# A change to a kernel

A Trainium2 kernel in raw Bass. Each change is traced through the code before it is run; then its result is given, and at the end why.

## The inputs

From the reference program:

~~~python
D_MODEL = 1024
BATCH = 1
SEQ = 512
DEPTH = 1
HEAD_DIM = 64
ATTN_WIDTH = D_MODEL // 2
N_ATTN_HEADS = ATTN_WIDTH // HEAD_DIM
N_KV_HEADS = 2
KV_WIDTH = N_KV_HEADS * HEAD_DIM
WINDOW = 128
BLOCK = 128
ROPE_THETA = 500000.0
ROTARY_DIM = HEAD_DIM // 4
POOL_WINDOWS = (2, 4, 8, 16)
N_POOL_GROUPS = len(POOL_WINDOWS)
POOL_WIDTH = D_MODEL // 2
POOL_GROUP_WIDTH = POOL_WIDTH // N_POOL_GROUPS
MIX_WIDTH = ATTN_WIDTH + POOL_WIDTH
IN_WIDTH = ATTN_WIDTH + 2 * KV_WIDTH + POOL_WIDTH
D_FF = 2816
EPS = 1e-6
DEPTH_2 = 2
CHUNK = 64
ROPE_THETA_2 = 10000.0
A_Q_HEADS = (D_MODEL // 2) // HEAD_DIM
A_KV_HEADS = A_Q_HEADS // 4
A_WINDOW = 128
A_PREV_CHUNKS = A_WINDOW // CHUNK
B_KEY_DIM = 128
B_VAL_DIM = 128
B_HEADS = (D_MODEL // 2) // B_VAL_DIM
B_BLOCK = 32
C_HEADS = D_MODEL // HEAD_DIM
C_PREV_CHUNKS = 8
REL_CLIP = 128
CONV_WIDTH = 3
A_Q_DIM = A_Q_HEADS * HEAD_DIM
A_KV_DIM = A_KV_HEADS * HEAD_DIM
B_QK_DIM = B_HEADS * B_KEY_DIM
B_V_DIM = B_HEADS * B_VAL_DIM
def setup_inputs(seed=0):
    out = dict(first_inputs(seed))
    for name, value in second_inputs(seed + 1).items():
        if name != "x":
            out[name + "_2"] = value
    return out
def setup_inputs(seed=0):
    import zlib
    import numpy as np
    out = dict(_drawn_inputs(seed))
    spreads = {}
    factors = {'sink_logits': 64.0, 'even_sinks_2': 64.0, 'hgrn_norm_w_2': 7.749, 'ffn_conv_b_2': 3.335}
    for name, (base, spread) in spreads.items():
        noise = np.random.default_rng([zlib.crc32(name.encode()), seed]).standard_normal(out[name].shape)
        drawn = base * np.exp(spread * noise) if base else spread * noise
        out[name] = jnp.asarray(drawn.astype(out[name].dtype))
    for name, factor in factors.items():
        out[name] = (out[name] * factor).astype(out[name].dtype)
    return out
~~~

## The kernel

This version passes the check below. Parts that the changes do not touch are left out, as marked.

~~~python
import concourse.bass as bass
import numpy as np
from concourse import mybir
from contextlib import ExitStack
F32 = mybir.dt.float32
F32R = mybir.dt.float32r
U32 = mybir.dt.uint32
U16 = mybir.dt.uint16
ALU = mybir.AluOpType
ACT = mybir.ActivationFunctionType
P = 128
T = 512
D = 1024
KD = D // P
F = 2816
KF = F // P
# ... lines 17 to 25 left out
PAIR = 2 * KD * P
# ... lines 27 to 31 left out
SEVEN = ("up1", "up2")
PLAIN = 6
QUAD = KD // 2 * P
XQ = KD // 2 * HALF
TAIL = 516
_VECS = [
    ("ffn1_norm", KD), ("mix_norm", KD), ("ffn2_norm", KD), ("final_norm", KD), ("norm_w_2", 8 * KD),
    ("ffn_conv_w_2", 2 * 3 * KF), ("ffn_conv_b_2", 2 * KF), ("pool_scale", 4), ("hgrn_norm_w_2", 4),
# ... lines 40 to 57 left out
STAGES = [
    Stage("up1", "in", KF, KF, "silu"), Stage("down1", "down", 2 * KD, KD, "add"),
    Stage("in1", "in", 5, 10, "weave"), Stage("out1", "in", KD // 2, 2 * KD, "weave_add", first=4),
    Stage("up2", "in", KF, KF, "silu"), Stage("down2", "down", 2 * KD, KD, "add"),
    Stage("in2", "in", 11, 22, "weave"), Stage("out2", "in", KD // 2, 2 * KD, "weave_hold", first=4),
    Stage("up3", "in", KF, KF, "conv"), Stage("down3", "down", 2 * KD, KD, "hold"),
    Stage("in3", "in", 12, 16, "stream", lead=64), Stage("out3", "in", KD // 2, 2 * KD, "split", first=4),
    Stage("up4", "in", KF, KF, "conv"), Stage("down4", "down", 2 * KD, KD, "hold"),
# ... lines 66 to 69 left out
    _s.q0, _s.g0, _s.p0 = _q, _g, _p
# ... lines 71 to 107 left out
def wait(eng, sem, count):
    if not isinstance(count, int) or count > 0:
        eng.wait_ge(sem, count)
# ... lines 111 to 116 left out
def repeat(eng, n, body, first=0, last=0):
# ... lines 118 to 129 left out
def build(nc, x_t, vecs, weights, mixer_consts, pool_tab, small_consts, pool_w, sinks, rel_bias, out_t, scratch, skew, stop=None):
# ... lines 131 to 133 left out
    with ExitStack() as ctx:
        base = nc.sbuf_base
        place = [(base + 31) // 32 * 32]
        ROOM = T * 4
# ... lines 138 to 146 left out
        act = new("act", 2 * KF * T, F32R)
# ... lines 148 to 150 left out
        raw = new("raw", 2 * PAIR)
        w_hi = new("w_hi", 2 * PAIR, F32R)
        w_lo = new("w_lo", 2 * PAIR, F32R)
# ... lines 154 to 182 left out
        act32 = at("act32", [P, KF * T], F32, act_at)
        w_sum = at("w_sum", [P, 3 * QUAD], F32, act_at + 22 * ROOM)
# ... lines 185 to 188 left out
        open_hi = at("open_hi", [P, PAIR], F32R, act_at + 8 * ROOM)
        open_lo = at("open_lo", [P, PAIR], F32R, act_at + 12 * ROOM)
# ... lines 191 to 221 left out
        raw_landed = [sem(f"raw_landed{k}") for k in range(2)]
# ... lines 223 to 336 left out
        w_summed = sem("w_summed")
        w_sum_hi_ready, w_sum_lo_ready = sem("w_sum_hi_ready"), sem("w_sum_lo_ready")
# ... lines 339 to 348 left out
        def pool_gpsimd(eng):
            for g, w in enumerate(POOL_WINDOWS):
# ... lines 351 to 354 left out
                wait(eng, pool_diff, g)
# ... lines 356 to 443 left out
        def pair_load_act(eng, step):
# ... lines 445 to 449 left out
            eng.dma_start(raw[:, q % 2 * PAIR:(q % 2 + 1) * PAIR], weights[st.name][q - st.q0]).then_inc(raw_landed[q % 2], 16)
# ... lines 451 to 474 left out
        def slot_dve(eng, i, link, between=lambda: None):
# ... lines 476 to 676 left out
        def rope_sp(sp, a, j):
# ... lines 678 to 681 left out
            wait(sp, g_rope_read, r)
# ... lines 683 to 907 left out
        def wait_act(eng, sem, count):
# ... lines 909 to 911 left out
            wait(eng, sem, count)
        def piece_of(q, p):
            n = PAIR_TILES[q] * P // 4
            return slice(q % 2 * PAIR + p * n, q % 2 * PAIR + (p + 1) * n)
# ... lines 916 to 928 left out
        def k_piece(t, q, p):
            own = t[:, q % 2 * PAIR:(q % 2 + 1) * PAIR].rearrange("p (a k) -> p a k", a=2)
            return own[:, :, p * PAIR // 8:(p + 1) * PAIR // 8]
        def open_piece(t, p):
            return t[:, :].rearrange("p (a k) -> p a k", a=2)[:, :, p * PAIR // 8:(p + 1) * PAIR // 8]
# ... lines 934 to 942 left out
        def last_part(t, q, part):
            n = LAST_TILES[1] * P // 2
            return t[:, q % 2 * PAIR + part * n:q % 2 * PAIR + (part + 1) * n]
        def tile_half(t, q, j):
            return t[:, q % 2 * PAIR + j * KD * P:q % 2 * PAIR + (j + 1) * KD * P]
        FREED = (31, 22, 23, 24, 25, 28, 26, 29, 27, 30)
        def act_hi(name, f):
            return FREED[f] if name in ("down1", "down2") and f < len(FREED) else KF + f if name in ("down1", "down2") else f
        def act_lo(name, f):
            return (16 + f) % KF if name in ("down1", "down2") else KF + f
        def own_act(f):
            return chunk(act32, (16 + f) % KF)
# ... lines 955 to 958 left out
        def quad(t, n, count=1):
            return t[:, n * QUAD:(n + count) * QUAD]
# ... lines 961 to 964 left out
        def seven_index(st, f):
            return SEVEN.index(st.name) * (KF - PLAIN) + f - PLAIN
# ... lines 967 to 969 left out
        def first_piece(t, j):
            w = KD * P // X_LOADS
            return t[:, 0:PAIR].rearrange("p (a k) -> p a k", a=2)[:, :, j * w:(j + 1) * w]
        @block.sync
        def _(sp):
            for st in stages:
                src = weights[st.name]
                def load(i, s, st=st, src=src):
                    per = 2 if st.kind == "in" else 4
                    slot = (st.q0 + s) % 2
                    wait(sp, lo_rounded, st.q0 + s - 1 + per * i)
                    if st.kind == "in":
                        n = PAIR
# ... lines 983 to 989 left out
                    if st.q0 == 0 and s == 0 and isinstance(i, int) and i == 0:
                        w = KD * T // X_LOADS
                        for j in range(X_LOADS):
                            done = raw_landed[0] if j == X_LOADS - 1 else first_landed[j]
                            sp.dma_start(first_piece(raw, j), first_piece(a, j)).then_inc(done, 16)
# ... lines 995 to 1000 left out
                    sp.dma_start(raw[:, slot * PAIR:slot * PAIR + n], a).then_inc(raw_landed[slot], 16)
# ... lines 1002 to 1048 left out
        def _(pe):
# ... lines 1050 to 1065 left out
            def product(b, hi, lo, rhs_hi, rhs_lo, start, stop, more=False):
                own = bank(b) if isinstance(b, int) else b
                pe.matmul(own, hi, rhs_hi, start=start, stop=False, skip_group_check=more)
                pe.matmul(own, hi, rhs_lo, start=False, stop=False, skip_group_check=more)
                return pe.matmul(own, lo, rhs_hi, start=False, stop=stop, skip_group_check=more)
# ... lines 1071 to 1098 left out
            def last_tile_pe(st):
                n, q = DOWNS.index(st.name), st.q0 + 2 * KD - 2
                b = 2 * ((st.g0 + KD - 1) % 2)
                for hf in range(2):
                    for f in range(KF):
# ... lines 1104 to 1112 left out
                        last = product(bank(b + hf)[:, cols(hf)], tile_of(w_hi, slot, t), tile_of(w_lo, slot, t),
                                       half_chunk(act, act_hi(st.name, f), hf), half_chunk(act, act_lo(st.name, f), hf),
                                       f == 0, f == KF - 1)
                        if hf == 1 and f == LAST_TILES[0] - 1:
                            last.then_inc(pair_done, 1)
                        if f == KF - 1:
# ... lines 1119 to 1207 left out
            def value_product(st, pair, kk, n):
                q, k, first = st.q0 + pair, 4 * (pair % 2) + kk, 2 * ((st.g0 + 1) % 2)
                b = ((6, 7, 2 - first, 3 - first), (first, first + 1, 5, 6))[pair // 2][n]
                at_ = q % 2 * PAIR + kk * T
# ... lines 1212 to 1269 left out
            def tile_of(w, slot, t):
                return w[:, slot * PAIR + t * P:slot * PAIR + (t + 1) * P]
# ... lines 1272 to 1308 left out
            def seven_pe(st, f):
                n, q = seven_index(st, f), st.q0 + f
# ... lines 1311 to 1317 left out
                def quarter(own, blocks, c, start):
                    for k in range(KD // 2):
                        x_hi = xq[:, c * XQ + k * HALF:c * XQ + (k + 1) * HALF]
                        x_lo = xq[:, (7 + c) * XQ + k * HALF:(7 + c) * XQ + (k + 1) * HALF]
                        last = product(own, *blocks[k], x_hi, x_lo, start and k == 0, k == KD // 2 - 1, more=not start)
# ... lines 1323 to 1325 left out
                if f == PLAIN:
                    pe.wait_ge(xq_ready, SEVEN.index(st.name) + 1)
# ... lines 1328 to 1330 left out
                pe.wait_ge(w_sum_lo_ready, 3 * n + 1)
# ... lines 1332 to 1334 left out
                pe.wait_ge(w_sum_lo_ready, 3 * n + 2)
                quarter(ra, of_sum(1), 5, False).then_inc(seven_done, 1)
                pe.wait_ge(seven_kept, 3 * n + 3)
                pe.wait_ge(w_sum_lo_ready, 3 * n + 3)
# ... lines 1339 to 1399 left out
            for st in stages:
# ... lines 1401 to 1410 left out
                elif st.kind == "in":
# ... lines 1412 to 1416 left out
                    def body(i, u=2, st=st, r_hi=r_hi, r_lo=r_lo, ready=ready, mixed=mixed, stats_at=stats_at, halves=halves):
                        for s in range(u):
# ... lines 1419 to 1427 left out
                            if not begins and not second and not follows:
                                wait(pe, lo_rounded, st.q0 + s + 1 + 2 * i)
                            if not (isinstance(i, int) and i < 2 and s == 0 and not mixed):
                                wait(pe, evacuated, st.g0 + s - 1 + 2 * i)
                            elif i:
                                pe.wait_ge(evacuated, st.g0)
                            for k in range(KD):
# ... lines 1435 to 1450 left out
                                if s == 0:
                                    wait(pe, ready[0], ready[1] + k + 1)
# ... lines 1453 to 1462 left out
                    if st.name in SEVEN:
                        for i in range(PLAIN // 2):
                            body(i)
                        for f in range(PLAIN, KF):
# ... lines 1467 to 1471 left out
                else:
                    a0 = KF * ("down1", "down2", "down3", "down4").index(st.name)
                    late = st.name in ("down1", "down2")
                    def body(i, st=st, a0=a0, late=late):
                        for mm in range(2):
# ... lines 1477 to 1480 left out
                            wait(pe, evacuated, st.g0 + mm - 1 + 2 * i)
                            f = 0
                            for half in range(2):
                                s = 2 * mm + half
                                slot = (st.q0 + s) % 2
                                wait(pe, lo_rounded, st.q0 + s + 1 + 4 * i)
                                if mm == 0 and not late:
                                    wait(pe, act_ready, a0 + sum(HALF_TILES[:half + 1]))
                                for t in range(HALF_TILES[half]):
                                    if late and mm == 0 and isinstance(i, int) and i == 0:
                                        pe.wait_ge(act_ready, a0 + f + 1)
                                    last = product(b, tile_of(w_hi, slot, t), tile_of(w_lo, slot, t),
                                                   chunk(act, act_hi(st.name, f)), chunk(act, act_lo(st.name, f)), f == 0, f == KF - 1)
# ... lines 1494 to 1496 left out
        def round_weights(eng, q, i, per):
            slot = q % 2
            wait(eng, raw_landed[slot], 16 * (q // 2 + 1) + 8 * per * i)
            wait(eng, pair_done, q - 1 + per * i)
            n = PAIR_TILES[q] * P
            w = slice(slot * PAIR, slot * PAIR + n)
            eng.activation(w_hi[:, w], raw[:, w], ACT.Copy).then_inc(hi_rounded, 1)
        def round_piece(eng, piece):
            if piece:
                q, p = piece
                if p == 0:
                    eng.wait_ge(raw_landed[q % 2], 16 * (q // 2 + 1))
                    eng.wait_ge(pair_done, q - 1)
                w = piece_of(q, p)
                eng.activation(w_hi[:, w], raw[:, w], ACT.Copy).then_inc(hi_piece, 1)
        def rest_piece(eng, piece):
            if piece:
# ... lines 1514 to 1516 left out
                ins = eng.tensor_tensor(w_lo[:, w], raw[:, w], w_hi[:, w].bitcast(F32), ALU.subtract)
                if p == 3:
                    ins.then_inc(lo_rounded, 1)
        def rest_weights(eng, q, i, per):
            slot = q % 2
            wait(eng, hi_rounded, whole_rounds(q) + per * i)
            n = PAIR_TILES[q] * P
            w = slice(slot * PAIR, slot * PAIR + n)
            eng.tensor_tensor(w_lo[:, w], raw[:, w], w_hi[:, w].bitcast(F32), ALU.subtract).then_inc(lo_rounded, 1)
# ... lines 1526 to 1528 left out
        def add_square(eng, r, m, parity):
            wait(eng, sq_ready, KD * r + m + 1)
            wait(eng, ssum_ready, KD * r + m)
# ... lines 1532 to 1543 left out
        def rest_x(eng, n, m, col):
            wait(eng, x_hi_ready, KD * n + m + 1)
# ... lines 1546 to 1548 left out
        def _(eng):
            def root(r):
                wait(eng, ms_ready, r + 1)
# ... lines 1552 to 1580 left out
            def break_out_act(st, bar):
                q = st.q0 + st.pairs
                for m in range(KD):
                    if m < 3:
                        round_piece(eng, (q - 1, m + 1))
                    elif m < 7:
                        if m == 3:
                            eng.wait_ge(raw_landed[q % 2], 16 * (q // 2 + 1))
                        eng.activation(open_piece(open_hi, m - 3), k_piece(raw, q, m - 3), ACT.Copy)\
# ... lines 1590 to 1597 left out
            def next_weights_piece(st, q, p):
                if p == 0:
                    eng.wait_ge(raw_landed[(q + 1) % 2], 16 * ((q + 1) // 2 + 1))
                    eng.wait_ge(pair_done, q)
                eng.activation(next_piece(w_hi, st, q + 1, p), next_piece(raw, st, q + 1, p), ACT.Copy)\
# ... lines 1603 to 1649 left out
            def break_act(st, bar):
                q = st.q0 + st.pairs
                eng.wait_ge(raw_landed[(q - 1) % 2], 16 * ((q - 1) // 2 + 1))
                eng.wait_ge(pair_done, q - 2)
                for part in range(2):
                    eng.activation(last_part(w_hi, q - 1, part), last_part(raw, q - 1, part), ACT.Copy)\
# ... lines 1656 to 1659 left out
                if not ends:
                    eng.wait_ge(raw_landed[q % 2], 16 * (q // 2 + 1))
                    eng.activation(tile_half(w_hi, q, 1), tile_half(raw, q, 1), ACT.Copy).then_inc(tile1_hi, 1)
# ... lines 1663 to 1672 left out
                eng.activation(tile_half(w_hi, q, 0), tile_half(raw, q, 0), ACT.Copy).then_inc(hi_rounded, 1)
                (value_chunks_act if st.name == "down3" else chunks_act)(st, bar, q)
            def silu(f, f0):
                eng.wait_ge(gate_ready, f0 + 1 + f)
                wait(eng, prod_ready, f0 + f)
                eng.activation(gated[:, :], gate[:, :], ACT.Silu).then_inc(gated_ready, 1)
            def round_pair_summed(st, f):
                n, q = seven_index(st, f), st.q0 + f
                eng.wait_ge(w_summed, 4 * n + 2)
                eng.wait_ge(pair_done, q - 1)
                w = slice(q % 2 * PAIR, (q % 2 + 1) * PAIR)
                eng.activation(w_hi[:, w], raw[:, w], ACT.Copy).then_inc(hi_rounded, 1)
            def round_sum(st, f, c):
                n = seven_index(st, f)
                eng.wait_ge(w_summed, 4 * n + (3, 4, 4)[c])
                if n:
                    eng.wait_ge(seven_done, 6 * (n - 1) + (3, 5, 6)[c])
                eng.activation(quad(w_sum_hi, c), quad(w_sum, c), ACT.Copy).then_inc(w_sum_hi_ready, 1)
# ... lines 1691 to 1693 left out
            def round_act(st, f, f0):
                a, name = SEVEN.index(st.name), ("down1", "down2")[SEVEN.index(st.name)]
                last = (KF - PLAIN) * (a + 1) - 1
                if f < 4:
                    eng.wait_ge(w_sum_lo_ready, 3 * (last + 1))
                elif f < 10:
                    eng.wait_ge(seven_done, 6 * last + (3, 5, 6)[(f - 4) // 2])
                else:
                    eng.wait_ge(pair_done, st.q0 + KF)
                eng.wait_ge(prod_ready, f0 + f + 1)
                eng.activation(chunk(act, act_hi(name, f)), own_act(f), ACT.Copy).then_inc(prod_hi, 1)
            def seven_act(st, f, f0):
                nxt, a = f + 1, SEVEN.index(st.name)
                if f < PLAIN:
                    if 0 < f < PLAIN - 2:
                        round_weights(eng, st.q0 + f + 2, 0, 0)
                    if f == PLAIN - 2:
                        round_pair_summed(st, PLAIN)
                        for c in range(3):
                            round_sum(st, PLAIN, c)
# ... lines 1714 to 1720 left out
                n = seven_index(st, f)
                ra, rb, _ = seven_banks(st, f)
                more = nxt < KF
                wait(eng, fourth_ready, n)
                keep(prod[:, 0:HALF], ra, 6 * n + 1)
                if more:
                    round_pair_summed(st, nxt)
                else:
                    round_weights(eng, st.q0 + KF, 0, 0)
# ... lines 1730 to 1733 left out
                if more:
                    round_sum(st, nxt, 0)
# ... lines 1736 to 1738 left out
                if more:
                    round_sum(st, nxt, 1)
                    round_sum(st, nxt, 2)
# ... lines 1742 to 1745 left out
                if not more:
                    round_weights(eng, st.q0 + KF + 1, 0, 0)
                    for j in range(8, KF):
# ... lines 1749 to 1753 left out
            for j in range(X_LOADS):
                last = j == X_LOADS - 1
                eng.wait_ge(raw_landed[0] if last else first_landed[j], 16)
                eng.activation(first_piece(w_hi, j), first_piece(raw, j), ACT.Copy).then_inc(hi_rounded if last else first_hi, 1)
# ... lines 1758 to 1760 left out
            eng.wait_ge(raw_landed[1], 16)
            for p in range(4):
                eng.activation(k_piece(w_hi, 1, p), k_piece(raw, 1, p), ACT.Copy).then_inc(hi_rounded if p == 3 else second_hi, 1)
            for m in range(KD):
                square_apart(eng, 0, m)
            for st in stages:
# ... lines 1767 to 1836 left out
                f0 = KF * ("up1", "up2", "up3", "up4").index(st.name) if st.name.startswith("up") else 0
# ... lines 1838 to 1851 left out
                def pair_step(i, s, per, st=st, f0=f0):
                    f = s + 2 * i
                    if st.evac in ("silu", "conv"):
                        next_weights(i, s, per)
                        wait(eng, gate_ready, f0 + 1 + f)
# ... lines 1857 to 1875 left out
                if st.name in SEVEN:
                    for f in range(KF):
# ... lines 1878 to 1897 left out
        def _(eng):
# ... lines 1899 to 1903 left out
            def inverse(r):
                wait(eng, std_ready, r + 1)
                eng.reciprocal(inv4, std4).then_inc(inv_ready, 1)
                wait(eng, spread, r + 1)
# ... lines 1908 to 1988 left out
            def opening_rest(st, q, p):
# ... lines 1990 to 1993 left out
                ins = eng.tensor_tensor(open_piece(open_lo, p), k_piece(raw, q, p), open_piece(open_hi, p).bitcast(F32), ALU.subtract)
# ... lines 1995 to 2025 left out
            def next_rest(st, q, p):
# ... lines 2027 to 2030 left out
                eng.tensor_tensor(next_piece(w_lo, st, q + 1, p), next_piece(raw, st, q + 1, p),
                                  next_piece(w_hi, st, q + 1, p).bitcast(F32), ALU.subtract)\
                    .then_inc(lo_rounded if p == 3 else next_lo, 1)
            def value_chunks_dve(st, bar, q):
                order = tiles_in_order(st)
                for i in range(len(order) + 2):
# ... lines 2037 to 2042 left out
                    if i == 1:
                        eng.wait_ge(hi_rounded, whole_rounds(q))
                        eng.tensor_tensor(tile_half(w_lo, q, 0), tile_half(raw, q, 0), tile_half(w_hi, q, 0).bitcast(F32),
                                          ALU.subtract).then_inc(lo_rounded, 1)
                    if i == 4:
                        evacuate_half(st, 1)
                    if 2 <= i < 6:
                        hf, m = order[i - 2]
                        rest_x_half(st, bar, m, hf)
                    if i == 5:
                        inverse_half(st, 1)
                    if i in (11, 13, 15, 17):
                        next_rest(st, q, (i - 11) // 2)
            def second_half_dve(st, bar, q):
                for m in range(1, KD + 2):
                    if m < KD:
                        scale_half(st, bar, m, 1)
                    if m >= 2:
                        rest_x_half(st, bar, m - 2, 1)
                half = KD * T // 2
                for p in range(4):
                    next_rest(st, q, p)
                    if p == 1:
                        eng.wait_ge(sq_ready, KD * (bar["stat"] + 1))
                    if p in (1, 2):
                        link(eng.tensor_tensor(squares[:, 0:half], squares[:, 0:half], squares[:, half:2 * half], ALU.add))
                        half //= 2
                eng.tensor_tensor(ssum[:, :], squares[:, 0:T], squares[:, T:2 * T], ALU.add).then_inc(ssum_ready, KD)
            def break_dve(st, bar):
                q, n = st.q0 + st.pairs, DOWNS.index(st.name)
                eng.wait_ge(last_hi, n + 1)
                eng.tensor_tensor(last_part(w_lo, q - 1, 0), last_part(raw, q - 1, 0), last_part(w_hi, q - 1, 0).bitcast(F32),
                                  ALU.subtract).then_inc(last_lo, 1)
                eng.wait_ge(pair_done, q - 2)
                own = bank(2 * ((st.g0 + KD - 2) % 2))
                if st.evac == "add":
                    to = chunk(h, KD - 2)
                    eng.scalar_tensor_tensor(to, own, st.factor, to, ALU.mult, ALU.add).then_inc(evacuated, 1)
                else:
                    eng.tensor_copy(chunk(y, KD - 2), own).then_inc(evacuated, 1)
                eng.wait_ge(hi_rounded, whole_rounds(q - 1))
                eng.tensor_tensor(last_part(w_lo, q - 1, 1), last_part(raw, q - 1, 1), last_part(w_hi, q - 1, 1).bitcast(F32),
                                  ALU.subtract).then_inc(lo_rounded, 1)
                add_square(eng, st.stat, KD - 2, 0)
                ends = bar["x_index"] is None
                if not ends:
                    eng.wait_ge(tile1_hi, n + 1)
                    link(eng.tensor_tensor(tile_half(w_lo, q, 1), tile_half(raw, q, 1), tile_half(w_hi, q, 1).bitcast(F32), ALU.subtract))
                evacuate_half(st, 0)
                inverse_half(st, 0)
                if ends:
                    for m in range(KD):
                        if m == KD - 2:
                            evacuate_half(st, 1)
                        scale_half(st, bar, m, 0)
                    inverse_half(st, 1)
                    for m in range(KD):
                        scale_half(st, bar, m, 1)
                    return
                if st.name == "down3":
                    value_chunks_dve(st, bar, q)
                    return
                for m in range(KD + 2):
                    if m < KD:
                        scale_half(st, bar, m, 0)
                    if m == 1:
                        eng.wait_ge(hi_rounded, whole_rounds(q))
                        eng.tensor_tensor(tile_half(w_lo, q, 0), tile_half(raw, q, 0), tile_half(w_hi, q, 0).bitcast(F32),
                                          ALU.subtract).then_inc(lo_rounded, 1)
                    if m == 4:
                        evacuate_half(st, 1)
                    if m == KD - 1:
                        inverse_half(st, 1)
                    if m == KD + 1:
                        scale_half(st, bar, 0, 1)
# ... lines 2118 to 2136 stand in the diff
                    .then_inc(w_sum_lo_ready, 1)
            def rest_act(st, f, f0):
                name = ("down1", "down2")[SEVEN.index(st.name)]
                eng.wait_ge(prod_hi, f0 + f + 1)
                eng.tensor_tensor(chunk(act, act_lo(name, f)), own_act(f), chunk(act, act_hi(name, f)).bitcast(F32), ALU.subtract)\
                    .then_inc(act_ready, 1)
            def gated_product(st, f, f0):
                eng.wait_ge(gated_ready, f0 + f + 1)
                if f < PLAIN:
                    eng.wait_ge(evacuated, st.g0 + f + 1)
                    eng.tensor_tensor(own_act(f), gated[:, :], up[:, :], ALU.mult).then_inc(prod_ready, 1)
                    return
                ra, _, _ = seven_banks(st, f)
                eng.wait_ge(pair_done, st.q0 + f + 1)
                eng.scalar_tensor_tensor(own_act(f)[:, 0:HALF], ra, -1.0, gated[:, 0:HALF], ALU.mult, ALU.mult).then_inc(evacuated, 1)
                eng.wait_ge(fourth_ready, seven_index(st, f) + 1)
                eng.scalar_tensor_tensor(own_act(f)[:, HALF:T], up[:, HALF:T], -1.0, gated[:, HALF:T], ALU.mult, ALU.mult)\
                    .then_inc(prod_ready, 1)
            def scaled_quarters(st):
                for k in range(KD):
                    own = chunk(h, k).rearrange("p (a t) -> p a t", a=2)
                    by = rstd[:, :].rearrange("p (a t) -> p a t", a=2)
                    c, j = 2 * (k // 4), k % 4
                    to = xq32[:, xq_lo_at(c, 2)].rearrange("p (a k t) -> p a k t", a=2, k=KD // 2)[:, :, j, :]
                    ins = eng.scalar_tensor_tensor(to, own, column(vec, COL[("ffn1_norm", "ffn2_norm")[SEVEN.index(st.name)]] + k), by,
                                                   ALU.mult, ALU.mult)
                link(ins)
            def sum_quarters(st):
                x11, x21, x12, x22, s2, s1, s4 = (xq32[:, xq_lo_at(c)] for c in range(7))
                link(eng.tensor_tensor(s1, x22, x21, ALU.subtract))
                link(eng.scalar_tensor_tensor(s2, s1, -1.0, x11, ALU.mult, ALU.subtract))
                eng.tensor_tensor(x21, x11, x21, ALU.subtract)
                eng.scalar_tensor_tensor(s4, x12, -1.0, s2, ALU.mult, ALU.subtract).then_inc(xq_sum, 1)
            def rest_quarters(st):
                a = SEVEN.index(st.name)
                for j, c in enumerate((0, 2, 4, 6)):
                    count = min(2, 7 - c)
                    eng.wait_ge(xq_hi_ready, 4 * a + j + 1)
                    ins = eng.tensor_tensor(xq[:, xq_lo_at(c, count)], xq32[:, xq_lo_at(c, count)],
                                            xq[:, xq_hi_at(c, count)].bitcast(F32), ALU.subtract)
                ins.then_inc(xq_ready, 1)
            def seven_dve(st, f, f0):
                if f < PLAIN:
                    b = 5 if f == 0 else 2 * ((st.g0 + f) % 2)
                    eng.wait_ge(pair_done, st.q0 + f + 1)
                    eng.tensor_tensor(gate[:, :], bank(b), rstd[:, :], ALU.mult).then_inc(gate_ready, 1)
                    wait(eng, prod_ready, f0 + f)
                    eng.tensor_tensor(up[:, :], bank(b + 1), rstd[:, :], ALU.mult).then_inc(evacuated, 1)
# ... lines 2185 to 2191 stand in the diff
                    gated_product(st, f, f0)
                    if f == 1:
                        scaled_quarters(st)
                        sum_quarters(st)
                    if f == 3:
                        rest_quarters(st)
                    return
                n, nxt = seven_index(st, f), f + 1
                ra, rb, rc = seven_banks(st, f)
# ... lines 2201 to 2208 stand in the diff
                rest_weights(eng, st.q0 + nxt, 0, 0)
                if more:
                    rest_sum(st, nxt, 0)
                else:
                    for j in range(3):
                        rest_act(st, j, f0)
                eng.wait_ge(seven_kept, 3 * n + 3)
                eng.wait_ge(seven_done, 6 * n + 5)
                wait(eng, prod_ready, f0 + f)
                eng.tensor_tensor(up[:, HALF:T], ra, prod[:, HALF:T], ALU.add).then_inc(fourth_ready, 1)
                if more:
                    rest_sum(st, nxt, 1)
                else:
                    for j in range(3, 6):
                        rest_act(st, j, f0)
                eng.wait_ge(seven_done, 6 * n + 6)
                eng.tensor_tensor(gate[:, HALF:T], rb, up[:, 0:HALF], ALU.add).then_inc(gate_ready, 1)
                if more:
                    rest_sum(st, nxt, 2)
            def seven_last_dve(st, f0):
                gated_product(st, KF - 1, f0)
                for j in range(6, 8):
                    rest_act(st, j, f0)
                rest_weights(eng, st.q0 + KF + 1, 0, 0)
                for j in range(8, KF):
                    rest_act(st, j, f0)
            eng.memset(sq[:, 0:2 * P], 0.0).then_inc(warm_clear, 1)
            eng.memset(lbs[:, :], EPS)
            link(eng.memset(shifted[:, 0:2], 0.0))
            for j in range(X_LOADS):
                last = j == X_LOADS - 1
                if last:
                    eng.wait_ge(hi_rounded, 1)
                else:
                    eng.wait_ge(first_hi, j + 1)
                eng.tensor_tensor(first_piece(w_lo, j), first_piece(raw, j), first_piece(w_hi, j).bitcast(F32), ALU.subtract)\
                    .then_inc(lo_rounded if last else first_lo, 1)
                for m in range(j * KD // X_LOADS, (j + 1) * KD // X_LOADS):
                    rest_x(eng, 0, m, COL["ffn1_norm"])
            for p in range(4):
                if p < 3:
                    eng.wait_ge(second_hi, p + 1)
                else:
                    eng.wait_ge(hi_rounded, whole_rounds(1))
                eng.tensor_tensor(k_piece(w_lo, 1, p), k_piece(raw, 1, p), k_piece(w_hi, 1, p).bitcast(F32), ALU.subtract)\
                    .then_inc(lo_rounded if p == 3 else second_lo, 1)
            sum_squares(eng, 0, link)
            for st in stages:
                if st.name in IN:
                    a = IN.index(st.name)
                    end = KD * st.groups
                    if a:
                        hgrn_begin_dve(eng, link)
                    for g in range(1, end + 1):
                        if a and g == 26:
                            eng.wait_ge(std_ready, st.stat + 1)
                            eng.reciprocal(inv4, std4).then_inc(inv_ready, 1)
                        if g == (8, 31)[a]:
                            if a == 0:
                                eng.wait_ge(std_ready, st.stat + 1)
                                eng.reciprocal(inv4, std4).then_inc(inv_ready, 1)
                                eng.wait_ge(sink_landed, 16)
                                link(eng.tensor_scalar(neg_sink, sink_col, -1.0, None, ALU.mult))
                                eng.memset(gate[:, :], 1.0)
                                eng.wait_ge(pair_done, st.q0)
                                link(eng.memset(csum[:, 0:PAD + 1], 0.0))
                            eng.wait_ge(spread, st.stat + 1)
                            eng.tensor_copy(rstd[:, :], bank(STATS_BANK)).then_inc(rstd_ready, 1)
                            eng.wait_ge(rstd_ready, (2, 4)[a])
                        if a and g == 34:
                            hgrn_clear_dve(eng, link)
                        if g % KD == 0 and (a == 0 or g >= 4 * KD):
                            for j in (0, 1, 2, 3) if a and g == 4 * KD else (g // KD - 1,):
                                wait_tile(eng, st, j)
                                b = {2: TURN_BANK, 3: TURN_BANK + 1, 4: 3}.get(j if a else 0, 2 * ((st.g0 + j) % 2))
                                eng.tensor_tensor(tile_at(a, j), bank(b), rstd[:, :], ALU.mult).then_inc(evacuated, 1)
                                if a == 0 and j in (0, 1, 3):
                                    eng.wait_ge(evacuated, st.g0 + j + 1)
# ... lines 2287 to 2381 left out
                f0 = KF * ("up1", "up2", "up3", "up4").index(st.name) if st.name.startswith("up") else 0
                conv0 = KF * (st.name == "up4")
# ... lines 2384 to 2398 left out
                def pair_step(i, s, per, st=st, f0=f0, conv0=conv0, layer=layer):
                    f = s + 2 * i
                    b = 2 * ((st.g0 + s) % 2) if st.kind == "in" else 2 * ((st.g0 + s // 2) % 2)
                    if isinstance(i, int) and i == 0 and s == 0 and st.evac in ("silu", "conv"):
                        b = 5
                    done = st.q0 + s + 1 + per * i
                    if st.evac in ("silu", "conv"):
                        wait(eng, pair_done, done)
                        if st.evac == "silu":
                            eng.tensor_tensor(gate[:, :], bank(b), rstd[:, :], ALU.mult).then_inc(gate_ready, 1)
                            eng.tensor_tensor(up[:, :], bank(b + 1), rstd[:, :], ALU.mult).then_inc(evacuated, 1)
                        else:
                            eng.tensor_tensor(shifted[:, 2:], bank(b), rstd[:, :], ALU.mult).then_inc(u_ready, 1)
                            eng.tensor_tensor(up[:, :], bank(b + 1), rstd[:, :], ALU.mult).then_inc(evacuated, 1)
                            cw = COL["ffn_conv_w_2"] + layer * 3 * KF
                            tap = [column(vec, cw + j * KF + f) for j in range(3)]
                            cb = column(vec, COL["ffn_conv_b_2"] + layer * KF + f)
                            wait(eng, u_ready, conv0 + 1 + f)
                            eng.tensor_scalar(prod[:, :], shifted[:, 2:], tap[2], cb, ALU.mult, ALU.add)\
                                .then_inc(conv_a, 1)
                            wait(eng, conv_a, conv0 + 1 + f)
                            eng.scalar_tensor_tensor(gate[:, :], shifted[:, 1:T + 1], tap[1], prod[:, :], ALU.mult, ALU.add)\
                                .then_inc(conv_b, 1)
                            wait(eng, conv_b, conv0 + 1 + f)
                            eng.scalar_tensor_tensor(gate[:, :], shifted[:, 0:T], tap[0], gate[:, :], ALU.mult, ALU.add)\
                                .then_inc(gate_ready, 1)
                        next_weights(i, s, per)
                        wait(eng, gated_ready, f0 + 1 + f)
                        wait(eng, evacuated, st.g0 + s + 1 + 2 * i)
                        eng.tensor_tensor(prod[:, :], gated[:, :], up[:, :], ALU.mult).then_inc(prod_ready, 1)
                    elif st.evac == "project":
                        wait(eng, pair_done, done)
                        out = chunk(proj, f, 2 * T).rearrange("p (a t) -> p a t", a=2)
                        both = bank(b, 2).rearrange("p (a t) -> p a t", a=2)
                        eng.tensor_tensor(out, both, rstd[:, None, :].to_broadcast([P, 2, T]), ALU.mult)\
                            .then_inc(evacuated, 1)
                    elif st.kind == "in" or s % 2:
                        wait_act(eng, pair_done, done)
                        ms = [2 * s + 4 * i, 2 * s + 1 + 4 * i] if st.kind == "in" else [s // 2 + 2 * i]
                        for k, m in enumerate(ms):
                            if st.evac == "add":
                                ins = eng.scalar_tensor_tensor(chunk(h, m), bank(b + k), st.factor, chunk(h, m), ALU.mult, ALU.add)
                            else:
                                ins = eng.tensor_copy(chunk(y, m), bank(b + k))
                        ins.then_inc(evacuated, 1)
                        for k, m in enumerate(ms):
                            if st.x_index is not None:
                                rest_x(eng, st.x_index, m, st.next_norm)
                            add_square(eng, st.stat, m, k if st.kind == "in" else s // 2)
                    if st.evac not in ("silu", "conv"):
                        next_weights(i, s, per)
                    if st.evac in ("silu", "conv"):
                        wait(eng, prod_hi, f0 + 1 + f)
                        eng.tensor_tensor(chunk(act, KF + f), prod[:, :], chunk(act, f).bitcast(F32), ALU.subtract)\
                            .then_inc(act_ready, 1)
                if st.name in SEVEN:
                    for f in range(KF):
                        seven_dve(st, f, f0)
                    seven_last_dve(st, f0)
                elif st.woven:
                    pass
                elif st.kind == "in":
                    def body(i, u=2, st=st):
                        for s in range(u):
                            pair_step(i, s, 2)
                    repeat(eng, st.pairs // 2, body, first=int(st.evac != "hold"), last=1)
                    if st.pairs % 2:
                        body(st.pairs // 2, u=1)
                else:
                    def body(i, st=st):
                        for s in range(4):
                            if isinstance(i, int) and i == KD // 2 - 1 and s and st.name in DOWNS:
                                continue
                            pair_step(i, s, 4)
                    repeat(eng, KD // 2, body, last=1)
                if st.name in DOWNS:
# ... lines 2475 to 2480 stand in the diff
            eng.dma_start(tiny[0:16, 240:242], rel_bias[:, 0:2]).then_inc(table_landed, 16)
            eng.wait_ge(table_landed, 32)
            eng.tensor_copy(shifted[0:16, 2:2 + 3 * P], tiny[0:16, 240:241].to_broadcast([16, 3 * P])).then_inc(far_ready, 1)
            eng.wait_ge(far_ready, 1)
            eng.dma_start(scratch[:, 0:3 * P], shifted[0:16, 2:2 + 3 * P]).then_inc(table_landed, 16)
            eng.wait_ge(table_landed, 48)
# ... lines 2487 to 2492 stand in the diff
                    stream_gpsimd(eng)
                if st.name in IN:
                    eng.wait_ge(pair_done, st.q0)
                    a = IN.index(st.name)
                    eng.dma_start(mconst[:, :], mixer_consts[a]).then_inc(const_landed, 16)
                    if a == 0:
                        eng.memset(swapped[:, :], 0.0).then_inc(swap_clear, 1)
                        eng.dma_start(ptab[:, :], pool_tab).then_inc(tab_landed, 16)
                        eng.dma_start(pw[:, :], pool_w).then_inc(tab_landed, 16)
                if st.name == "in1":
                    pool_gpsimd(eng)
                if st.name in HALVED and BARRIERS[st.name]["kind"] == "post":
                    bar, n = BARRIERS[st.name], HALVED.index(st.name)
                    tail = bar["x_index"] is None
                    for hf, m in tiles_in_order(st):
                        if tail and (m % 2 if hf else m % 3 == 2):
                            continue
                        if hf:
                            eng.wait_ge(scaled_ready, bar["h0"] - 8 + m + 1)
                        else:
                            eng.wait_ge(a_scaled, KD * (n - 1) + m + 1)
                        own = half_chunk(h, m, hf)
                        done = tail_pool if tail else h_ready if hf else a_h
                        eng.tensor_tensor(own, own, (tail_product(m, hf) if tail else (gate, gated)[m % 2])[:, cols(hf)], ALU.add)\
                            .then_inc(done, 1)
            if stop is not None:
                eng.wait_ge(evacuated, stages[-1].g0 + stages[-1].groups)
                if stages[-1].name in BARRIERS:
                    eng.wait_ge(h_ready, BARRIERS[stages[-1].name]["h0"] + KD)
                eng.dma_start(out_t, h[:, :]).then_inc(out_landed, 16)
                eng.wait_ge(out_landed, 16)
def lay_out(inputs):
    a = {k: np.asarray(v) for k, v in inputs.items()}
    feat = lambda v: v.reshape(-1, P).T
    x_t = a["x"][0].T.reshape(KD, P, T).transpose(1, 0, 2).reshape(P, KD * T)
    vecs = np.concatenate([feat(a[n].reshape(-1)) for n, _ in _VECS], axis=1)
    def tiles(w):
        k, m = w.shape
        return w.reshape(k // P, P, m // P, P).transpose(2, 1, 0, 3).reshape(m // P, P, k)
    def pairs(t):
        return t.reshape(-1, 2, P, t.shape[-1]).transpose(0, 2, 1, 3).reshape(-1, P, 2 * t.shape[-1])
    def split(t, first, order):
        t = t.reshape(-1, P, KD, P)[:, :, order].reshape(-1, P, D)
        both = [t[:, :, :first * P], t[:, :, first * P:]]
        cols = [b.transpose(1, 0, 2).reshape(P, -1) for b in both]
        return np.concatenate(cols, axis=1).reshape(P, -1, PAIR).transpose(1, 0, 2)
    def twin(g, u):
        return pairs(np.stack([tiles(g), tiles(u)], axis=1).reshape(2 * KF, P, D))
    w = {}
    w["up1"] = twin(a["ffn1_w_gate"][0], a["ffn1_w_up"][0])
    w["down1"] = tiles(a["ffn1_w_down"][0])
    w["in1"] = pairs(tiles(a["w_in"][0])[IN1_ORDER])
    w["out1"] = split(tiles(a["w_out"][0]), BY["out1"].first, [4, 5, 6, 7, 0, 1, 2, 3])
    w["up2"] = twin(a["ffn2_w_gate"][0], a["ffn2_w_up"][0])
    w["down2"] = tiles(a["ffn2_w_down"][0])
    w["in2"] = pairs(tiles(a["even_w_in_2"][0])[IN2_ORDER])
    w["out2"] = split(tiles(a["even_w_out_2"][0]), BY["out2"].first, [4, 5, 6, 7, 0, 1, 2, 3])
    w["up3"] = twin(a["ffn_w_up_2"][0][:, :F], a["ffn_w_up_2"][0][:, F:])
    w["down3"] = tiles(a["ffn_w_down_2"][0])
    values = a["odd_w_in_2"][0][:, 2 * D:].reshape(2, 4, P, 2, T).transpose(3, 0, 2, 1, 4).reshape(4, P, PAIR)
    w["in3"] = np.concatenate([values, pairs(tiles(a["odd_w_in_2"][0][:, :2 * D])[IN3_ORDER])])
    w["out3"] = split(tiles(a["odd_w_out_2"][0]), BY["out3"].first, [0, 1, 2, 3, 4, 5, 6, 7])
    w["up4"] = twin(a["ffn_w_up_2"][1][:, :F], a["ffn_w_up_2"][1][:, F:])
    w["down4"] = tiles(a["ffn_w_down_2"][1])
    arrays = {"x_t": x_t, "vecs": vecs, **{f"w_{n}": v for n, v in w.items()}}
    arrays["pool_w"] = a["pool_w"][0].transpose(1, 0, 2).reshape(P, 4 * P)
    arrays["sinks"] = np.concatenate([a["sink_logits"][0], a["even_sinks_2"][0]]).reshape(1, 16)
    arrays["rel_bias"] = a["odd_rel_bias_2"][0][:, ::-1]
    return arrays
def shape_constants():
    t = np.arange(T, dtype=np.float32)
    p = np.arange(P)
    eye = np.eye(P, dtype=np.float32)
    def rotary(theta, dim, head=64):
# ... lines 2567 to 2613 left out
~~~

## The check

Each version is built for the chip and then run in the instruction-level simulator with its race detector on. The run must end, and the outputs must be finite and agree with the reference within bounds. A version can fail by a data race, a semaphore race, a deadlock, NaN or inf, wrong values, a read of memory that it has not written, or a refusal by the build. The simulator fills memory that was never written with NaN and refuses most reads of bytes that still belong to an earlier tile.

## Change 1, to the kernel above

~~~diff
--- before.py
+++ after.py
@@ -2118,19 +2118,6 @@
                     if m >= 2:
                         rest_x_half(st, bar, m - 2, 0)
                 second_half_dve(st, bar, q)
-            def sum_pair(st, f):
-                n, q = seven_index(st, f), st.q0 + f
-                own = raw[:, q % 2 * PAIR:(q % 2 + 1) * PAIR]
-                g1, g2, u1, u2 = (quad(own, k) for k in range(4))
-                eng.wait_ge(raw_landed[q % 2], 16 * (q // 2 + 1))
-                wait(eng, w_sum_lo_ready, 3 * n)
-                eng.tensor_tensor(quad(w_sum, 1), g1, u1, ALU.add).then_inc(w_summed, 1)
-                eng.wait_ge(w_summed, 4 * n + 1)
-                eng.tensor_tensor(u1, u1, u2, ALU.add).then_inc(w_summed, 1)
-                eng.wait_ge(w_summed, 4 * n + 2)
-                eng.tensor_tensor(quad(w_sum, 0), g1, u1, ALU.add).then_inc(w_summed, 1)
-                eng.wait_ge(w_summed, 4 * n + 3)
-                eng.tensor_tensor(quad(w_sum, 2), quad(w_sum, 0), g2, ALU.add).then_inc(w_summed, 1)
             def rest_sum(st, f, c):
                 eng.wait_ge(w_sum_hi_ready, 3 * seven_index(st, f) + c + 1)
                 eng.tensor_tensor(quad(w_sum_lo, c), quad(w_sum, c), quad(w_sum_hi, c).bitcast(F32), ALU.subtract)\
@@ -2185,7 +2172,6 @@
                     if 0 < f < PLAIN - 2:
                         rest_weights(eng, st.q0 + f + 2, 0, 0)
                     if f == PLAIN - 2:
-                        sum_pair(st, PLAIN)
                         rest_weights(eng, st.q0 + PLAIN, 0, 0)
                         for c in range(3):
                             rest_sum(st, PLAIN, c)
@@ -2201,8 +2187,6 @@
                 more = nxt < KF
                 if f > PLAIN:
                     gated_product(st, f - 1, f0)
-                if more:
-                    sum_pair(st, nxt)
                 eng.wait_ge(seven_kept, 3 * n + 1)
                 eng.wait_ge(seven_done, 6 * n + 2)
                 eng.tensor_tensor(gate[:, 0:HALF], rc, prod[:, 0:HALF], ALU.add)
@@ -2475,6 +2459,19 @@
                     break_dve(st, BARRIERS[st.name])
         @block.gpsimd
         def _(eng):
+            def sum_pair(st, f):
+                n, q = seven_index(st, f), st.q0 + f
+                own = raw[:, q % 2 * PAIR:(q % 2 + 1) * PAIR]
+                g1, g2, u1, u2 = (quad(own, k) for k in range(4))
+                eng.wait_ge(raw_landed[q % 2], 16 * (q // 2 + 1))
+                wait(eng, w_sum_lo_ready, 3 * n)
+                eng.tensor_tensor(quad(w_sum, 1), g1, u1, ALU.add).then_inc(w_summed, 1)
+                eng.wait_ge(w_summed, 4 * n + 1)
+                eng.tensor_tensor(u1, u1, u2, ALU.add).then_inc(w_summed, 1)
+                eng.wait_ge(w_summed, 4 * n + 2)
+                eng.tensor_tensor(quad(w_sum, 0), g1, u1, ALU.add).then_inc(w_summed, 1)
+                eng.wait_ge(w_summed, 4 * n + 3)
+                eng.tensor_tensor(quad(w_sum, 2), quad(w_sum, 0), g2, ALU.add).then_inc(w_summed, 1)
             eng.wait_ge(x_landed[X_LOADS], 16)
             eng.dma_start(sink_col, sinks.to_broadcast([P, 16])).then_inc(sink_landed, 16)
             eng.dma_start(scratch[:, 3 * P:5 * P], rel_bias[:, 1:257]).then_inc(table_landed, 16)
@@ -2487,6 +2484,9 @@
             eng.dma_start(skew.rearrange("h (p w) -> h p w", w=5 * P + 1)[:, :, 0:5 * P],
                           scratch[:, None, :].to_broadcast([16, P, 5 * P])).then_inc(table_landed, 16)
             for st in stages:
+                if st.name in SEVEN:
+                    for f in range(PLAIN, KF):
+                        sum_pair(st, f)
                 if st.name == "in3":
                     eng.wait_ge(pair_done, st.q0)
                     eng.dma_start(mask3[:, :], mixer_consts[2][:, 2 * T:2 * T + P]).then_inc(const_landed, 16)
~~~

### Trace

1. The diff, hunk by hunk.
 - Hunk 1 removes `sum_pair` from the VectorE block. It reads and writes `raw`, writes `w_sum`, waits on `raw_landed` and `w_sum_lo_ready`, and increments `w_summed`.
 - Hunk 2 removes `sum_pair(st, PLAIN)` at `f == PLAIN - 2`, ahead of `rest_weights(eng, st.q0 + PLAIN, 0, 0)`.
 - Hunk 3 removes `sum_pair(st, nxt)`, which preceded `rest_weights(eng, st.q0 + nxt, 0, 0)`.
 - Hunk 4 defines the same body in the GpSimd block.
 - Hunk 5 runs it there for `f` 6 to 21 in each stage of `SEVEN`, at the head of the stage loop.

2. Operand legality. `raw` and `w_sum` are fp32 in SBUF, their quads each `[128, 512]`; no PSUM bank is named. The Trainium skill's GPSIMD page permits an elementwise `TENSOR_TENSOR` there and bars PSUM. QUAD is 4*128 = 512, so PAIR = 2048 is exactly four quads. Legal.

3. Order inside the moved body. Does `u1 += u2` overtake the first read of `u1`? `eng.wait_ge(w_summed, 4 * n + 1)` closes that. The third add waits for 4n+2 and reads the new `u1`. The fourth waits for 4n+3 and reads quad 0 of `w_sum`. All four increments come from one engine, so `w_summed` keeps one producer.

4. Reuse of `w_sum`. At n = 0, `wait(eng, w_sum_lo_ready, 0)` does nothing and no earlier sum exists. At n = 1 it needs 3: three `rest_sum` calls, each after `w_sum_hi_ready`, so both readers of the old quads are finished. At n = 15 it needs 45. For up2, n = 16 needs 48, all of up1. Between the stages `act` serves down1, but the up2 pair's `raw_landed` follows a load gated by `lo_rounded`, which VectorE raises only after its down1 work. In the other direction, `round_act` for f < 4 waits for `3 * (last + 1)`, covering chunks 22 to 24. Closed.

5. Deadlock. With up1 at q0 = 0, pair 6 needs `raw_landed[0]` at 64, the fourth load of slot 0. That load waits for `lo_rounded` 5, from pairs 0 to 4, none of which needs a sum. Then GpSimd raises `w_summed` to 2, ScalarE rounds pair 6, and VectorE raises `lo_rounded` to 7. Pair 7 needs `w_sum_lo_ready` 3, from `rest_sum(st, PLAIN, c)`, which needs `w_summed` 3 and 4. No cycle appears. The prologue's GpSimd waits on its DMAs precede the loop and do not depend on sums.

6. Who holds `raw` until the third and fourth adds have read it? The load of pair 8 goes to slot 0, where pair 6 lies. Its printed gate is `wait(sp, lo_rounded, st.q0 + s - 1 + per * i)`: for pair 8 the value is 7. The seventh increment is the end of `rest_weights` for pair 6, after `hi_rounded`. ScalarE's `round_pair_summed` produces that after `eng.wait_ge(w_summed, 4 * n + 2)`, here 2. So the chain to the DMA contains only the first two GpSimd adds.

7. The remaining two read that same slot: `quad(w_sum, 0)` takes `g1, u1`, columns 0 to 511 and 1024 to 1535, and `quad(w_sum, 2)` takes `g2`, columns 512 to 1023. Their increments, 3 and 4, are awaited only by `round_sum`. VectorE's `rest_sum`, which follows that, stands after `rest_weights` in program order, so it adds nothing before `lo_rounded` 7. Formerly both adds stood ahead of `rest_weights` on VectorE's strict FIFO; the move deleted that edge.

8. Does another printed wait restore it? `pair_done` orders the `w_hi` writer against TensorE, and TensorE can reach pair 6 only after its rounding. Neither names `w_summed` 4 on the SP queue. The load writes all 2048 columns through `raw[:, slot * PAIR:slot * PAIR + n]`. Lines 995 to 1000 of the load are left out; the printed gate alone does not order it. The long rounding copies may usually outlast two 512-column adds, but duration is not an ordering.

9. Middle and last trips. At f = 12, n = 6: pair 14's load waits for `lo_rounded` 13, fed by pair 12's rounding after `w_summed` 26, while adds 27 and 28 still read. At pair 21 the down1 load into slot 1 has the same gap. It recurs on every trip with a later load.

10. Other removed neighbours. `gated_product` and the adds on `prod`, `gate` and `up` keep their own waits on `pair_done`, `seven_kept` and `seven_done`. `rest_weights` reads the rewritten `raw` through `hi_rounded`, after `w_summed` 4n+2. No fault there.

11. The one fault found is the DMA refilling a `raw` slot, unordered with GpSimd's third and fourth sums. It is met first with pair 8 over pair 6. A happens-before detector reports this whatever the timing, so a data race is forecast; the residual doubt is the omitted loader lines.

Verdict before the run: it fails with a data race (chance of passing: 9 in 100).

### Result

The version failed with a data race.

~~~text
RaceCondition: Single-core race (core 0)
WRITE(raw_52) without proper synchronization with prior op READ(raw_52) which is Pool instruction #14, but this WRITE is only synchronized with Pool instructions through #13. The current op is SDMA packets on HWDGE queue of SP (qSPDynamicHW) engines 0,1,2,3,4,5,6,7,8,9,10,11,12,13,14,15 (#16 on engine 0).
Prior Instruction I-16837 :  PL TensorTensor wait:S[w_summed]>=2 out=[dt.float32@w_sum_75_set:[[1536, 128], [1, 512]]] in=[dt.float32@raw_52_set:[[4096, 128], [1, 512]], dt.float32@raw_52_set+1024:[[4096, 128], [1, 512]]] op=AluOpType.add  update:S[w_summed]++1
Current Instruction I-138 :  SP DMACopy out=[dt.float32@raw_52_set:[[4096, 128], [1, 2048]], R64[SP_bcreg0_lo:SP_bcreg0_hi]] in=[dt.float32@in_w_up1_set:R[SP_tmp_136][[2048, 128], [1, 2048]], R64[SP_bcreg0_lo:SP_bcreg0_hi]] queue=qSPDynamicHW mode=Copy oob_is_err=True cce_op=AluOpType.bypass single_packet=False ant_dge_precooked=True  update:S[raw_landed0]+=16
~~~

## Trying a fix

Steps 6 and 7 found this. Pool #14, `wait:S[w_summed]>=2`, reading `raw_52` and `raw_52+1024`, is the third add; #13 is the second. I-138 refills slot 0. A repair needs `w_summed` at 4n+4 before `lo_rounded`; the wait in `round_pair_summed` supplies it for both stages and step 9's later loads.

~~~diff
--- before.py
+++ after.py
@@ -1679,5 +1679,5 @@
             def round_pair_summed(st, f):
                 n, q = seven_index(st, f), st.q0 + f
-                eng.wait_ge(w_summed, 4 * n + 2)
+                eng.wait_ge(w_summed, 4 * n + 4)
                 eng.wait_ge(pair_done, q - 1)
                 w = slice(q % 2 * PAIR, (q % 2 + 1) * PAIR)
~~~

All four adds now precede `hi_rounded`, hence `lo_rounded` and the next load of the slot. No cycle appears: the sums need only the landed pair and `w_sum_lo_ready` at 3n, raised from the previous pair's rounded sums before ScalarE reaches this wait. The count equals the four increments per pair. The remaining risk is a hazard in left-out lines, such as other users of the memory under `w_sum` before up2, which the first race could have hidden. Chance of passing: 88 in 100.

The patched version passed the check.

The run confirms that the longer wait in `round_pair_summed` closes the race and adds no deadlock; the patched version was not run on a chip. It cures the fault, since `lo_rounded` now follows all four sums. It gives up the overlap of ScalarE's whole-pair rounding with the third and fourth adds, whose results the rounding does not read. One reason given before the run needs care: ScalarE's `round_sum` calls for the previous pair stand before this wait, but `w_sum_lo_ready` is raised by VectorE's `rest_sum`, and the printed code does not force that to happen before ScalarE reaches the wait. No cycle follows, because those `rest_sum` calls do not depend on the lengthened wait. A wait on VectorE before `rest_weights` is another place for the edge.

## Why change 1 failed

The deciding rule comes from the code and the message: a refill must be ordered after every reader of the slot. In the passing kernel all four adds preceded `rest_weights` on VectorE's own in-order queue, so `lo_rounded` covered them.

On a chip nothing orders the DMA after those reads either, and the Trainium skill's SBUF page says that a VectorE op with two SBUF inputs can block a GpSimd op that reads SBUF, which can delay them. Corruption is therefore possible; not run.

The trace in hindsight. The forecast was right. Steps 6 and 7 decided it. Recounted: `raw_landed` 64 and gate 5 for pair 6, gate 7 for pair 8, gate 13 with sums 27 and 28 at f = 12, and 22 for the down1 load after pair 21; all hold. Step 7 says that increments 3 and 4 are awaited only by `round_sum`; the fourth add itself also waits for 4n + 3, which puts no order on the SP queue. Step 8 rested partly on the omitted loader lines; the result settles that they give no ordering for the reported load. The patched version's pass settles that the deadlock examined in step 5 and the reuse examined in step 4 do not fail the check. No second fault showed.

To carry over. When some reads of a DMA-filled buffer move to another engine, recheck what releases the refill: the refill must be ordered after every moved read, through that semaphore or another wait, since program order on the old engine no longer supplies that edge.
